# A change to a kernel

A Trainium2 kernel in Tile. Each change is traced through the code before it is run; then its result is given, and at the end why.

## The inputs

From the reference program:

~~~python
D_MODEL = 1024
BATCH = 1
SEQ = 256
DEPTH = 2
HEAD_DIM = 64
ROT_DIM = HEAD_DIM // 4
ROPE_THETA = 500000.0
BLOCK_Q = 128
NORM_EPS = 1e-6
N_EVEN = (DEPTH + 1) // 2
N_ODD = DEPTH // 2
A_HEADS = 8
A_KV_HEADS = 2
IDX_HEADS = 8
IDX_DIM = 32
IDX_ROT = IDX_DIM // 4
TOPK_MAX = 256
B_HEADS = 8
DILATED_PATTERNS = ((128, 1), (512, 4), (2048, 16))
EVEN_SPLITS = (A_HEADS * HEAD_DIM, A_KV_HEADS * HEAD_DIM, A_KV_HEADS * HEAD_DIM,
               IDX_HEADS * IDX_DIM, IDX_DIM, IDX_HEADS,
               B_HEADS * HEAD_DIM, B_HEADS * HEAD_DIM, B_HEADS * HEAD_DIM)
EVEN_IN = sum(EVEN_SPLITS)
EVEN_MIX = (A_HEADS + B_HEADS) * HEAD_DIM
C_HEADS = 8
C_NOPE = 64
C_ROPE = 32
C_V = 64
Q_LORA = 256
KV_LORA = 128
D_RNN = 512
RG_BLOCKS = 8
RG_BW = D_RNN // RG_BLOCKS
CONV_W = 4
RG_C = 8.0
ODD_SPLITS = (Q_LORA, KV_LORA, C_ROPE, D_RNN, D_RNN)
ODD_IN = sum(ODD_SPLITS)
ODD_MIX = C_HEADS * C_V + D_RNN
D_FF = 3584
N_EXPERTS = 8
TOP_K = 2
D_FF_EXPERT = 3584
~~~

The reference program's inputs, by name, type and shape:

~~~text
x: float32 [1, 256, 1024]
ev_norm_mix: float32 [1, 1024]
ev_w_in: float32 [1, 1024, 2600]
ev_w_out: float32 [1, 1024, 1024]
ev_norm_ffn: float32 [1, 1024]
ffn_w_gate: float32 [1, 1024, 3584]
ffn_w_up: float32 [1, 1024, 3584]
ffn_w_down: float32 [1, 3584, 1024]
od_norm_mix: float32 [1, 1024]
od_w_in: float32 [1, 1024, 1440]
mla_q_norm: float32 [1, 256]
mla_w_uq: float32 [1, 256, 768]
mla_kv_norm: float32 [1, 128]
mla_w_ukv: float32 [1, 128, 1024]
rg_conv_w: float32 [1, 4, 512]
rg_conv_b: float32 [1, 512]
rg_w_a: float32 [1, 8, 64, 64]
rg_b_a: float32 [1, 512]
rg_w_x: float32 [1, 8, 64, 64]
rg_b_x: float32 [1, 512]
rg_lambda: float32 [1, 512]
od_w_out: float32 [1, 1024, 1024]
od_norm_ffn: float32 [1, 1024]
moe_router: float32 [1, 1024, 8]
moe_w_gate: float32 [1, 8, 1024, 3584]
moe_w_up: float32 [1, 8, 1024, 3584]
moe_w_down: float32 [1, 8, 3584, 1024]
final_norm: float32 [1024]
~~~

## The kernel

This version passes the check below. Parts that the changes do not touch are left out, as marked.

~~~python
from contextlib import ExitStack
import numpy as np
import concourse.bass as bass
import concourse.tile as tile
from concourse import mybir
F32 = mybir.dt.float32
F32R = mybir.dt.float32r
BF16 = mybir.dt.bfloat16
I32 = mybir.dt.int32
AF = mybir.ActivationFunctionType
ALU = mybir.AluOpType
AXX = mybir.AxisListType.X
PSUM = bass.MemoryType.PSUM
P = 128
S = 256
NT = 2
D = 1024
KD = 8
FF = 3584
NC = 7
NE = 8
CAP = 128
EPS = 1e-6
NEG = -1e30
PICKED = -3e38
TOPK = 64
AHEAD = 3
DEBUG = {}
CF = {}
# ... lines 30 to 33 left out
CF_W = _o
CE = {}
# ... lines 36 to 39 left out
CE_W = _o
CB = {}
# ... lines 42 to 45 left out
CB_W = _o
SV = {}
# ... lines 48 to 52 left out
SV_W = _o
def trunk(tc, I, out):
    nc = tc.nc
    ctx = ExitStack()
    with ctx:
        glob = ctx.enter_context(tc.tile_pool(name="glob", bufs=1))
        tiny = ctx.enter_context(tc.tile_pool(name="tiny", bufs=2))
        rawp = ctx.enter_context(tc.tile_pool(name="rawp", bufs=6))
        wp = ctx.enter_context(tc.tile_pool(name="wp", bufs=4))
        pb = ctx.enter_context(tc.tile_pool(name="pb", bufs=2, space=PSUM))
        ps = ctx.enter_context(tc.tile_pool(name="ps", bufs=4, space=PSUM))
        xs = glob.tile([P, NT, D], F32, name="xs")
        cf = glob.tile([P, CF_W], F32, name="cf")
        nc.sync.dma_start(xs[:, :, 0:512], I["x"][0])
        nc.sync.dma_start(cf, I["cf"])
        sv = glob.tile([P, SV_W], F32, name="sv")
        nc.sync.dma_start(xs[:, :, 512:1024], I["x"][1])
        nc.sync.dma_start(sv, I["sv"])
        cb = glob.tile([P, CB_W], BF16, name="cb")
        def c_f(n):
            return cf[:, CF[n][0]:CF[n][1]]
        def c_b(n):
            return cb[:, CB[n][0]:CB[n][1]]
        def c_s(n):
            return sv[:, SV[n][0]:SV[n][1]]
        idn = c_f("idn")
        sq = glob.tile([P, 512], BF16, name="sq")
        ones = glob.tile([P, P], F32, name="ones")
# ... lines 81 to 83 left out
        def pstile(w=512):
            return ps.tile([P, 512], F32, name="pst", tag="pst")[:, :w]
        def load(src, w, parts=1):
            t = rawp.tile([P, 4096], F32, name="raw", tag="raw")
            n = w // parts
            for i in range(0, w, n):
                nc.sync.dma_start(t[:, i:i + n], src[:, i:i + n])
            return t
        def carve(*shapes):
            t = rawp.tile([P, 4096], F32, name="raw", tag="raw")
            o, r = 0, []
            for sh in shapes:
                n = int(np.prod(sh))
                a = t[:, o:o + n]
                o += n
                names = "abcd"[:len(sh)]
                if len(sh) > 1:
                    a = a.rearrange(f"p ({' '.join(names)}) -> p {' '.join(names)}",
                                    **{names[i]: sh[i] for i in range(1, len(sh))})
                r.append(a)
            return r
        def split(src, w):
            h = wp.tile([P, 1024], F32R, name="wH", tag="wH")
            l = wp.tile([P, 1024], F32R, name="wL", tag="wL")
            nc.scalar.activation(h[:, :w], src, AF.Copy)
            nc.vector.tensor_tensor(l[:, :w], src, h[:, :w].bitcast(F32), op=ALU.subtract)
            return h[:, :w], l[:, :w]
        class Direct:
            def chunk(self, src, widths):
                self.raw, self.at = load(src, sum(widths)), 0
            def next(self, w):
                self.at += w
                return split(self.raw[:, self.at - w:self.at], w)
        class Stream:
            def __init__(self):
                self.plan, self.ready, self.made = [], [], 0
            def chunk(self, src, widths, parts=1):
                o = 0
                for w in widths:
                    self.plan.append((src if o == 0 else None, sum(widths), o, w, parts))
                    o += w
            def fill(self):
                while len(self.ready) <= AHEAD and self.made < len(self.plan):
                    src, total, o, n, parts = self.plan[self.made]
                    if src is not None:
                        self.raw = load(src, total, parts)
                    self.ready.append(split(self.raw[:, o:o + n], n))
                    self.made += 1
            def next(self, w):
                self.fill()
                r = self.ready.pop(0)
                assert r[0].shape[-1] == w
                return r
        ws = Stream()
        for n, w in (("w_idx", 592), ("w_qa", 1024), ("w_kva", 1024), ("w_qb", 1024), ("w_kb", 1024), ("w_vb", 1024)):
            ws.chunk(I[n], [w] * (2 if n == "w_kva" else 4), 4 if n in ("w_idx", "w_qa") else 1)
        for n in range(2):
            ws.chunk(I["w_eo"][n], [1024] * 4)
        for c in range(NC + 1):
            if c < NC:
                ws.chunk(I["f_gu"][2 * c], [1024] * 4)
                ws.chunk(I["f_gu"][2 * c + 1], [1024] * 4)
            if c > 0:
                ws.chunk(I["f_d"][c - 1], [1024] * 4)
        ws.chunk(I["w_c"], [832] * 4)
        ws.chunk(I["w_xr"], [1024] * 4)
        ws.chunk(I["w_uqkv"], [768, 768, 1024])
        ws.chunk(I["w_gr"], [1024] * 4)
        for n in range(2):
            ws.chunk(I["w_oo"][n], [1024] * 4)
        for j in range(NE * NC + 1):
            if j < NE * NC:
                ws.chunk(I["m_g"][j // NC, j % NC], [1024] * 4)
                ws.chunk(I["m_u"][j // NC, j % NC], [1024] * 4)
            if j > 0:
                ws.chunk(I["m_d"][(j - 1) // NC, (j - 1) % NC], [1024] * 4)
        later = tc.keep_in_program_order
        def behind(ins, prev):
            tc.add_manual_dep(ins.ins, prev.ins.name,
                              mybir.DependencyInfo(mybir.DependencyClass.NoSync, mybir.DependencyReason.DATA),
                              reason="order")
            return ins
        def mm3(group, w, prev=None):
            ins = []
            for o, a, b, st, sp in group:
                ins.append(nc.tensor.matmul(o, a[0], b[0], start=st, stop=False))
                ins.append(nc.tensor.matmul(o, a[w], b[1 - w], start=False, stop=False))
            for o, a, b, st, sp in group:
                ins.append(nc.tensor.matmul(o, a[1 - w], b[w], start=False, stop=sp))
            if prev is not None:
                for i in ins:
                    behind(i, prev)
        def rsqrt_mean(ss, n, width):
            q = tiny.tile([P, n], F32, name="rq", tag=f"rq{n}")
            nc.vector.tensor_scalar(q, ss, 1.0 / width, EPS, op0=ALU.mult, op1=ALU.add)
            i1 = tiny.tile([P, n], I32, name="ri", tag=f"ri{n}")
            nc.vector.tensor_scalar(i1, q.bitcast(I32), 1, None, op0=ALU.logical_shift_right)
            y = tiny.tile([P, n], F32, name="ry", tag=f"ry{n}")
            nc.vector.tensor_scalar(y.bitcast(I32), i1, -1.0, float(0x5F3759DF), op0=ALU.mult, op1=ALU.add)
            qh = tiny.tile([P, n], F32, name="rh", tag=f"rh{n}")
            nc.vector.tensor_scalar(qh, q, -0.5, None, op0=ALU.mult)
            t = tiny.tile([P, n], F32, name="rt", tag=f"rt{n}")
            for _ in range(3):
                for j in range(n):
                    c = slice(j, j + 1)
                    nc.vector.scalar_tensor_tensor(t[:, c], y[:, c], qh[:, c], y[:, c], op0=ALU.mult, op1=ALU.mult)
                for j in range(n):
                    c = slice(j, j + 1)
                    nc.vector.scalar_tensor_tensor(y[:, c], t[:, c], 1.5, y[:, c], op0=ALU.add, op1=ALU.mult)
            return y
        def sumsq(src, scratch, dst):
            later(nc.scalar.activation(scratch, src, AF.Square, accum_out=dst))
        def trans_split(src, ks, gain, H, L):
            for k0 in range(ks.start, ks.stop, 2):
                n = min(2, ks.stop - k0)
                pt = pstile().rearrange("p (k t) -> p k t", k=2)
                for k in range(n):
                    for tt in range(NT):
                        last = nc.tensor.transpose(pt[:, k, tt * P:(tt + 1) * P], src(k0 + k, tt), idn)
                if gain is None:
                    nc.scalar.activation(H[:, k0:k0 + n, :], pt[:, :n, :], AF.Copy)
                    nc.vector.tensor_tensor(L[:, k0:k0 + n, :], pt[:, :n, :],
                                            H[:, k0:k0 + n, :].bitcast(F32), op=ALU.subtract)
                else:
                    for k in range(n):
                        g = gain[:, k0 + k:k0 + k + 1]
                        nc.scalar.activation(H[:, k0 + k, :], pt[:, k, :], AF.Copy, scale=g)
                        nc.vector.scalar_tensor_tensor(L[:, k0 + k, :], pt[:, k, :], g,
                                                       H[:, k0 + k, :].bitcast(F32),
                                                       op0=ALU.mult, op1=ALU.subtract)
            return last
        class Norm:
            def __init__(self, gain, pool=None, fp=None):
                self.gain, self.fp = gain, fp
                self.ss = tiny.tile([P, 2, NT], F32, name="ss", tag="ss")
                if fp is None:
                    self.H = pool.tile([P, KD, S], F32R, name="hTH", tag="hTH")
                    self.L = pool.tile([P, KD, S], F32R, name="hTL", tag="hTL")
            def half(self, n, squares=True):
                ks = range(4 * n, 4 * n + 4)
                def src(k, tt):
                    return xs[:, tt, k * P:(k + 1) * P]
                if self.fp is None:
                    last = trans_split(src, ks, self.gain, self.H, self.L)
                else:
                    for k in range(ks.start, ks.stop, 2):
                        pt = pstile().rearrange("p (k t) -> p k t", k=2)
                        for i in range(2):
                            for tt in range(NT):
                                last = nc.tensor.transpose(pt[:, i, tt * P:(tt + 1) * P], src(k + i, tt), idn)
                        g = [self.gain[:, k + i:k + i + 1] for i in range(2)]
                        nc.scalar.activation(self.fp[:, k, :], pt[:, 0, :], AF.Copy, scale=g[0])
                        nc.vector.tensor_scalar(self.fp[:, k + 1, :], pt[:, 1, :], g[1], None, op0=ALU.mult)
                    self.more(n)
                if squares:
                    self.squares(n)
                return last
            def squares(self, n):
                for tt in range(NT):
                    sumsq(xs[:, tt, n * 512:(n + 1) * 512], sq, self.ss[:, n, tt:tt + 1])
            def rstd(self):
                t = tiny.tile([P, NT], F32, name="sst", tag="sst")
                later(nc.vector.tensor_tensor(t, self.ss[:, 0, :], self.ss[:, 1, :], op=ALU.add))
                return rsqrt_mean(t, NT, D)
        def spread(r, pool):
            rb = pool.tile([P, S], F32, name="rb", tag="rb")
            pt = pstile(S)
            for tt in range(NT):
                dg = pool.tile([P, P], F32, name="dg", tag="dg", bufs=2)
                nc.vector.tensor_scalar(dg, idn, r[:, tt:tt + 1], None, op0=ALU.mult)
                nc.tensor.matmul(pt[:, tt * P:(tt + 1) * P], ones, dg, start=True, stop=True)
            nc.scalar.activation(rb, pt, AF.Copy)
            return rb
        def proj_tok(n, H, L, evac, hook=None):
            pts = [pstile(), pstile()]
            kp = 4 if n <= 256 else 2
            for k0 in range(0, KD, kp):
                wH, wL = ws.next(kp * n)
                group = []
                for k in range(k0, k0 + kp):
                    m = slice((k - k0) * n, (k - k0 + 1) * n)
                    for tt in range(NT):
                        c = slice(tt * P, (tt + 1) * P)
                        group.append((pts[tt][:, :n], (H[:, k, c], L[:, k, c]), (wH[:, m], wL[:, m]),
                                      k == 0, k == KD - 1))
                mm3(group, 1)
                if hook is not None and k0 + kp == KD // 2:
                    hook()
            for tt in range(NT):
                evac(tt, pts[tt][:, :n])
        def prod_ch(o, H, L):
            wH, wL = ws.next(1024)
            mm3([(o, (wH[:, k * P:(k + 1) * P], wL[:, k * P:(k + 1) * P]), (H[:, k, :], L[:, k, :]),
                  k == 0, k == KD - 1) for k in range(KD)], 0)
        def out_proj(H, L, norm):
            for n in range(2):
                def ev(tt, p, n=n):
                    d = xs[:, tt, n * 512:(n + 1) * 512]
                    nc.vector.tensor_tensor(d, d, p, op=ALU.add)
                proj_tok(512, H, L, ev, (lambda: norm.half(0)) if n == 1 else None)
            norm.half(1)
        def rope(t, nh, hd, off, half, cc, ss, pool):
            w = 2 * half
            cc = cc.rearrange("p (t w) -> p t w", t=NT)
            ss = ss.rearrange("p (t w) -> p t w", t=NT)
            for tt in range(NT):
                a = pool.tile([P, nh, w], F32, name="rpa", tag="rpa", bufs=1)
                b = pool.tile([P, nh, w], F32, name="rpb", tag="rpb", bufs=1)
                x = t[:, tt, :, off:off + w]
                cB = cc[:, tt, None, :].to_broadcast([P, nh, w])
                s1 = ss[:, tt, None, 0:half].to_broadcast([P, nh, half])
                s2 = ss[:, tt, None, half:w].to_broadcast([P, nh, half])
                nc.vector.tensor_tensor(a, x, cB, op=ALU.mult)
                nc.vector.tensor_tensor(b[:, :, 0:half], x[:, :, half:w], s1, op=ALU.mult)
                nc.vector.tensor_tensor(b[:, :, half:w], x[:, :, 0:half], s2, op=ALU.mult)
                done = nc.vector.tensor_tensor(x, a, b, op=ALU.add)
            return done
        class Unit:
            def __init__(self, b, qT, kT, masks, va, cnt, o, pool, pairs=False):
                self.b, self.ns, self.w = b, b + 1, (b + 1) * P
                self.qT, self.kT, self.masks, self.va, self.cnt = qT, kT, masks, va, cnt
                self.o, self.pool, self.pairs = o, pool, pairs
            def scores(self):
                w = self.w
                sc = pb.tile([P, 2, 512], F32, name="pbt", tag="pbt")
                sc = sc.rearrange("p a (h s) -> p (a h) s", h=2)[:, :, :w]
                for h in range(4):
                    nc.tensor.matmul(sc[:, h, :], self.qT(h), self.kT(h)[:, :w], start=True, stop=False)
                    for i, (m, c0, c1) in enumerate(self.masks):
                        nc.tensor.matmul(sc[:, h, c0:c1], idb, m, start=False, stop=i == len(self.masks) - 1)
                mx = tiny.tile([P, 4], F32, name="mx", tag="mx")
                nc.vector.tensor_reduce(mx, sc, axis=AXX, op=ALU.max, negate=True)
                self.e = self.pool.tile([P, 4, S], F32, name="pe", tag="pe")
                for h in range(4):
                    nc.scalar.activation(self.e[:, h, :w], sc[:, h, :], AF.Exp, bias=mx[:, h:h + 1])
            def turn(self):
                self.pT = self.pool.tile([P, 2, 4, P], F32, name="pT", tag="pT")
                for st in range(self.ns):
                    tp = pstile().rearrange("p (h q) -> p h q", h=4)
                    for h in range(4):
                        nc.tensor.transpose(tp[:, h, :], self.e[:, h, st * P:(st + 1) * P], idn)
                    if self.cnt is None:
                        self.copy = nc.scalar.activation(self.pT[:, st], tp, AF.Copy)
                    else:
                        j = self.b + st
                        m = self.cnt[:, None, j * P:(j + 1) * P].to_broadcast([P, 4, P])
                        nc.vector.tensor_tensor(self.pT[:, st], tp, m, op=ALU.mult)
            def values(self):
# ... lines 332 to 336 left out
                rc = tiny.tile([P, 4], F32, name="rc", tag="rc")
                nc.vector.reciprocal(rc, ov[:, :, 64])
                for a in range(2 if self.pairs else 1):
                    n = 2 if self.pairs else 4
                    h = slice(a * n, (a + 1) * n)
                    nc.vector.tensor_tensor(self.o[:, a] if self.pairs else self.o, ov[:, h, 0:64],
                                            rc[:, h, None].to_broadcast([P, n, 64]), op=ALU.mult)
        def attend(units, after, before={}):
            n = len(units)
            for i in range(n + 2):
                if i in before:
# ... lines 348 to 356 left out
        def transposes(dst, blocks, rows=P):
            for i in range(0, len(blocks), 4):
                n = min(4, len(blocks) - i)
                tp = pstile()
                for j in range(n):
                    nc.tensor.transpose(tp[:rows, j * P:(j + 1) * P], blocks[i + j], idn)
                nc.scalar.activation(dst[:, i * P:(i + n) * P], tp[:rows, :n * P], AF.Copy)
        hs_ = ExitStack()
        hp = hs_.enter_context(tc.tile_pool(name="hp", bufs=1, reuse_waits="tile"))
        with ExitStack() as ph:
            ev = ph.enter_context(tc.tile_pool(name="ev", bufs=1, reuse_waits="tile"))
            ew = ph.enter_context(tc.tile_pool(name="ew", bufs=2, reuse_waits="tile"))
# ... lines 369 to 371 left out
            def c_e(n):
                return ce[:, CE[n][0]:CE[n][1]]
# ... lines 374 to 381 left out
            rm8 = tiny.tile([P, NT], F32, name="rm8", tag="rm8")
# ... lines 383 to 385 left out
            def copy_to(t, scale):
                def f(tt, p):
                    nc.scalar.activation(t[:, tt, :], p, AF.Copy, scale=scale[:, tt:tt + 1])
                return f
            ki4 = ev.tile([P, NT, 4, 32], F32, name="ki4")
            wi = tiny.tile([P, NT, 8], F32, name="wi", tag="wi")
            mA = [ev.tile([P, S], BF16, name=f"mA{b}")[:, :(b + 1) * P] for b in range(NT)]
            def rope_qk(t, nh):
                rope(t.rearrange("p t (h d) -> p t h d", d=64), nh, 64, 0, 8, c_e("ccA"), c_e("ssA"), ew)
            def turn4(dst, t):
                transposes(dst.rearrange("p a t -> p (a t)"),
                           [t[:, tt, a * P:(a + 1) * P] for a in range(4) for tt in range(NT)])
            def post_idx():
                rope(idx[:, :, 0:288].rearrange("p t (h d) -> p t h d", d=32), 9, 32, 0, 4,
                     c_e("ccI"), c_e("ssI"), ew)
                nc.vector.tensor_copy(ki4, idx[:, :, None, 256:288].to_broadcast([P, NT, 4, 32]))
                nc.vector.tensor_scalar(wi, idx[:, :, 288:296], 8.0 ** -0.5, None, op0=ALU.mult)
                transposes(qiT.rearrange("p a t -> p (a t)"),
                           [idx[:, tt, a * P:(a + 1) * P] for a in range(2) for tt in range(NT)])
                transposes(kiT, [ki4[:, tt].rearrange("p a d -> p (a d)") for tt in range(NT)])
            def indexer(b):
                w = (b + 1) * P
                acc = ew.tile([P, S], F32, name="acc", tag="acc")
                cbias = c_e("cb")[:, S - w:S]
                for h in range(4):
# ... lines 411 to 415 left out
                    rl = ew.tile([P, 2, S], F32, name="rl", tag="rl")
# ... lines 417 to 422 left out
                for r in range(TOPK // 8):
                    m8 = tiny.tile([P, 8], F32, name="m8", tag="m8")
                    nc.vector.max(m8, cur)
                    nxt = ew.tile([P, S], F32, name="wk", tag="wk")[:, :w]
                    nc.vector.match_replace(out=nxt, in_to_replace=m8, in_values=cur, imm_value=PICKED)
                    cur = nxt
                mm = ew.tile([P, S], F32, name="mm", tag="wk")[:, :w]
                nc.vector.tensor_scalar(mm, cur, PICKED, NEG, op0=ALU.not_equal, op1=ALU.mult)
                nc.vector.tensor_tensor(mA[b], mm, cbias, op=ALU.add)
            def ev_kv(tt, p):
                r = rm[:, tt:tt + 1]
                nc.scalar.activation(ka[:, tt, :], p[:, 0:128], AF.Copy, scale=r)
                nc.scalar.activation(vaA[:, tt, :, 0:64], p[:, 128:256].rearrange("p (n d) -> p n d", n=2), AF.Copy,
                                     scale=r)
            def ev_vb(tt, p):
                nc.scalar.activation(vaB[:, tt, :, 0:64], p.rearrange("p (n d) -> p n d", n=8), AF.Copy,
                                     scale=rm[:, tt:tt + 1])
# ... lines 440 to 451 left out
            transposes(kaT, [ka[:, tt, :] for tt in range(NT)])
            proj_tok(512, hH, hL, copy_to(kb, rm))
            rope_qk(qb, 8)
            turn4(qbT, qb)
            proj_tok(512, hH, hL, ev_vb)
            rope_qk(kb, 8)
            turn4(kbT, kb)
            def unit_a(b, n):
                w, q, r = (b + 1) * P, slice(b * P, (b + 1) * P), slice(n * 64, (n + 1) * 64)
                ov = o[:, b, 0:512].rearrange("p (i n d) -> p i n d", n=2, d=64)[:, :, n, :]
                return Unit(b, lambda h: qaT[r, h, q], lambda h: kaT[r, :], [(mA[b], 0, w)],
                            lambda h, st: vaA[:, st, n, :], None, ov, ew)
            def unit_b(b, hg):
                q = slice(b * P, (b + 1) * P)
                mk = [(c_b("tri"), 0, P)] if b == 0 else [(c_b("mB"), 0, S)]
                def hd(h):
                    return hg * 4 + (0, 2, 1, 3)[h]
                def pr(h):
                    hh = hd(h)
                    return slice((hh % 2) * 64, (hh % 2) * 64 + 64), hh // 2
                ov = o[:, b, 512 + hg * 256:512 + (hg + 1) * 256].rearrange("p (i n d) -> p n i d", n=2, d=64)
                return Unit(b, lambda h: qbT[pr(h)[0], pr(h)[1], q], lambda h: kbT[pr(h)[0], pr(h)[1], :],
                            mk, lambda h, st: vaB[:, st, hd(h), :], c_e("cnt"), ov, ew, pairs=True)
            oH = ev.tile([P, KD, S], F32R, name="oH")
            oL = ev.tile([P, KD, S], F32R, name="oL")
            def o_split(ks):
                return lambda: trans_split(lambda k, tt: o[:, tt, k * P:(k + 1) * P], ks, None, oH, oL)
            attend([unit_a(b, n) for b in range(NT) for n in range(2)]
                   + [unit_b(b, hg) for hg in range(2) for b in range(NT)],
                   {4: o_split(range(0, 4)), 6: o_split(range(4, 6)), 7: o_split(range(6, 8))})
            lam = c_s("lam")
            nl = glob.tile([P, 4], F32, name="nl")
            later(nc.vector.tensor_scalar(nl, lam, -1.0, None, op0=ALU.mult))
            ab = glob.tile([P, 4], F32, name="ab")
            nc.vector.tensor_tensor(ab, lam, nl, op=ALU.min)
            ex = glob.tile([P, 4], F32, name="ex")
            nc.scalar.activation(ex, ab, AF.Exp)
            s_ = glob.tile([P, 4], F32, name="lm_s")
            nc.vector.tensor_scalar(s_, ex, 2.0, None, op0=ALU.add)
            nc.vector.reciprocal(s_, s_)
            nc.vector.tensor_tensor(s_, s_, ex, op=ALU.mult)
            s2 = glob.tile([P, 4], F32, name="lm_s2")
            nc.vector.tensor_tensor(s2, s_, s_, op=ALU.mult)
            pl = glob.tile([P, 4], F32, name="pl")
            nc.vector.memset(pl, 1.0 / 17.0)
            for d in (15, 13, 11, 9, 7, 5, 3, 1):
                nc.vector.tensor_tensor(pl, pl, s2, op=ALU.mult)
                nc.vector.tensor_scalar(pl, pl, 1.0 / d, None, op0=ALU.add)
            nc.vector.tensor_tensor(pl, pl, s_, op=ALU.mult)
            nc.vector.tensor_scalar(nl, nl, 0.0, None, op0=ALU.max)
            nc.vector.scalar_tensor_tensor(pl, pl, 2.0, nl, op0=ALU.mult, op1=ALU.add)
            sp4 = glob.tile([P, 4], F32, name="sp4")
            sm4 = glob.tile([P, 4], F32, name="sm4")
            nc.vector.tensor_scalar(sp4, pl, 4.0, None, op0=ALU.mult)
            nc.vector.tensor_scalar(sm4, pl, -4.0, None, op0=ALU.mult)
            hb = glob.tile([P, 8], F32, name="hb")
            nc.vector.tensor_scalar(hb, sv[:, SV["ba"][0]:SV["bx"][1]], 0.5, None, op0=ALU.mult)
            norm = Norm(c_s("g_ef"), hp)
            out_proj(oH, oL, norm)
            if "ev" in DEBUG:
                nc.sync.dma_start(DEBUG["ev"].rearrange("t p d -> p t d"), xs)
        with ExitStack() as ph:
            ff = ph.enter_context(tc.tile_pool(name="ff", bufs=1, reuse_waits="tile"))
            fw = ph.enter_context(tc.tile_pool(name="fw", bufs=2, reuse_waits="tile"))
            hH, hL, rm = norm.H, norm.L, norm.rstd()
            rb = None
            y = []
            for tt in range(NT):
                y.append(pb.tile([P, 2, 512], F32, name=f"y{tt}", tag="pbt"))
            def ff_down(c, aH, aL):
                for f in range(4):
                    wH, wL = ws.next(1024)
                    group = []
                    for tt in range(NT):
                        t = slice(tt * P, (tt + 1) * P)
                        for n in range(2):
                            m = slice(n * 512, (n + 1) * 512)
                            group.append((y[tt][:, n, :], (aH[:, f, t], aL[:, f, t]), (wH[:, m], wL[:, m]),
                                          c == 0 and f == 0, c == NC - 1 and f == 3))
                    mm3(group, 1)
            pend = None
            for c in range(NC):
                aH = fw.tile([P, 4, S], F32R, name="aH", tag="aH")
                aL = fw.tile([P, 4, S], F32R, name="aL", tag="aL")
                for f in range(4):
                    gu = pstile().rearrange("p (a t) -> p a t", a=2)
                    for j in range(2):
                        prod_ch(gu[:, j, :], hH, hL)
                    if rb is None:
                        rb = spread(rm, ff)
                    sg = fw.tile([P, S], F32, name="sg", tag="sg")
                    su = fw.tile([P, S], F32, name="su", tag="su")
                    nc.vector.tensor_tensor(sg, gu[:, 0, :], rb, op=ALU.mult)
                    nc.scalar.activation(sg, sg, AF.Silu)
                    nc.vector.tensor_tensor(su, gu[:, 1, :], rb, op=ALU.mult)
                    nc.vector.tensor_tensor(sg, sg, su, op=ALU.mult)
                    nc.scalar.activation(aH[:, f, :], sg, AF.Copy)
                    nc.vector.tensor_tensor(aL[:, f, :], sg, aH[:, f, :].bitcast(F32), op=ALU.subtract)
                if pend is not None:
                    ff_down(*pend)
                pend = (c, aH, aL)
            ff_down(*pend)
            norm = Norm(c_s("g_om"), hp)
            for n in range(2):
                for tt in range(NT):
                    d = xs[:, tt, n * 512:(n + 1) * 512]
                    nc.vector.tensor_tensor(d, d, y[tt][:, n, :], op=ALU.add)
                norm.half(n)
            if "ff" in DEBUG:
                nc.sync.dma_start(DEBUG["ff"].rearrange("t p d -> p t d"), xs)
        mo = ctx.enter_context(tc.tile_pool(name="mo", bufs=1, side="right", reuse_waits="tile"))
        with ExitStack() as ph:
            od = ph.enter_context(tc.tile_pool(name="od", bufs=1, reuse_waits="tile"))
            ow = ph.enter_context(tc.tile_pool(name="ow", bufs=2, reuse_waits="tile"))
            cq, qf, kf = carve((NT, 416), (NT, 8, 96), (NT, 8, 96))
            gr, xr, cn, bdo = carve((4, S), (4, 3 + S), (NT, 384), (1024,))
            bd = bdo.rearrange("p (a j c) -> p a j c", a=2, j=4)
            nc.gpsimd.dma_start(bd, I["bd"])
            nc.gpsimd.memset(xr[:, :, 0:3], 0.0)
            hH, hL, rm = norm.H, norm.L, norm.rstd()
            def proj_ch(dst, hfs):
                for hf in hfs:
                    pt = pstile().rearrange("p (a t) -> p a t", a=2)
                    for f2 in range(2):
                        prod_ch(pt[:, f2, :], hH, hL)
                    if not rb:
                        rb.append(spread(rm, od))
                    nc.vector.tensor_tensor(dst[:, hf * 2:hf * 2 + 2, :], pt, rb[0][:, None, :].to_broadcast([P, 2, S]),
                                            op=ALU.mult)
            def copy_cq(tt, p):
                nc.scalar.activation(cq[:, tt, :], p, AF.Copy, scale=rm[:, tt:tt + 1])
            rb = []
            proj_tok(416, hH, hL, copy_cq)
            ss2 = tiny.tile([P, NT, 2], F32, name="ss2", tag="ss2")
            for tt in range(NT):
# ... lines 587 to 595 left out
            cHL = od.tile([P, 6, S], F32R, name="cHL", tag="cHL")
            cH, cL = cHL[:, 0:3, :], cHL[:, 3:6, :]
            trans_split(lambda k, tt: cn[:, tt, k * P:(k + 1) * P], range(3), sv[:, SV["g_q"][0]:SV["g_kv"][1]], cH, cL)
            vC = od.tile([P, NT, 8, 65], F32, name="vC")
            nc.gpsimd.memset(vC[:, :, :, 64:65], 1.0)
            for hg in range(2):
                uH, uL = ws.next(768)
                for tt in range(NT):
                    pt = pstile(384)
                    t = slice(tt * P, (tt + 1) * P)
                    mm3([(pt, (cH[:, k, t], cL[:, k, t]),
                          (uH[:, k * 384:(k + 1) * 384], uL[:, k * 384:(k + 1) * 384]), k == 0, k == 1)
                         for k in range(2)], 1)
                    nc.scalar.activation(qf[:, tt, hg * 4:hg * 4 + 4, :], pt.rearrange("p (h d) -> p h d", d=96),
                                         AF.Copy, scale=96.0 ** -0.5)
            uH, uL = ws.next(1024)
            for hg in range(2):
                for tt in range(NT):
                    pt = pstile()
                    t = slice(tt * P, (tt + 1) * P)
                    m = slice(hg * 512, (hg + 1) * 512)
                    mm3([(pt, (cH[:, 2, t], cL[:, 2, t]), (uH[:, m], uL[:, m]), True, True)], 1)
                    p4 = pt.rearrange("p (h d) -> p h d", d=128)
                    nc.scalar.activation(kf[:, tt, hg * 4:hg * 4 + 4, 0:64], p4[:, :, 0:64], AF.Copy)
# ... lines 620 to 624 left out
            for j in range(4):
                def cw(i):
                    return sv[:, SV["cw"][0] + i * 4 + j:SV["cw"][0] + i * 4 + j + 1]
                nc.scalar.activation(xc[:, j, :], xr[:, j, 0:S], AF.Identity, scale=cw(0),
                                     bias=c_s("cbias")[:, j:j + 1])
                for i in range(1, 4):
                    behind(nc.vector.scalar_tensor_tensor(xc[:, j, :], xr[:, j, i:i + S], cw(i), xc[:, j, :],
                                                          op0=ALU.mult, op1=ALU.add), roped)
            proj_ch(gr, (0,))
            qT, kT = carve((8, S), (8, S))
            def turn_qk(hg):
                h = range(hg * 4, hg * 4 + 4)
                for t_, s_ in ((qT, qf), (kT, kf)):
                    transposes(t_[0:96, hg * 4:hg * 4 + 4].rearrange("p a t -> p (a t)"),
                               [s_[:, tt, i, :] for i in h for tt in range(NT)], rows=96)
            def second():
                proj_ch(gr, (1,))
                gates()
                turn_qk(1)
            trd = mo.tile([P, 2, 4, S], F32, name="trd", tag="hnH")
            tr, den = trd[:, 0], trd[:, 1]
            def gates():
                for g, dst in ((0, tr), (1, ti)):
                    for j2 in range(2):
                        pt = pstile().rearrange("p (a t) -> p a t", a=2)
                        for a in range(2):
                            j = j2 * 2 + a
                            nc.tensor.matmul(pt[:, a, :], bd[:, g, j, :], xc[:, j, :], start=True, stop=True)
                            nc.scalar.activation(dst[:, j, :], pt[:, a, :], AF.Tanh, scale=0.5,
                                                 bias=hb[:, g * 4 + j:g * 4 + j + 1])
# ... lines 655 to 659 left out
            oH = hp.tile([P, KD, S], F32R, name="oH", tag="hTH")
            oL = hp.tile([P, KD, S], F32R, name="oL", tag="hTL")
            o = bdo.rearrange("p (t d) -> p t d", t=NT)
            def unit_c(b, hg):
                q = slice(b * P, (b + 1) * P)
                ov = o[:, b, hg * 256:(hg + 1) * 256].rearrange("p (i d) -> p i d", d=64)
                return Unit(b, lambda h: qT[0:96, hg * 4 + h, q], lambda h: kT[0:96, hg * 4 + h, :],
                            [(c_b("tri"), b * P, (b + 1) * P)],
                            lambda h, st: vC[:, st, hg * 4 + h, :], None, ov, ow)
            def o_split(ks):
                return lambda: trans_split(lambda k, tt: o[:, tt, k * P:(k + 1) * P], ks, None,
                                           oH[:, 4:8, :], oL[:, 4:8, :])
            units = [unit_c(b, hg) for hg in range(2) for b in range(NT)]
            attend(units,
                   {1: o_split(range(0, 2)), 3: o_split(range(2, 4))}, {1: second})
            for j in range(4):
                d, t = den[:, j, :], ti[:, j, :]
                nc.vector.tensor_scalar(d, th[:, j, :], 1.0, None, op0=ALU.add)
                nc.vector.reciprocal(d, d)
                nc.vector.scalar_tensor_tensor(d, th[:, j, :], 0.5, d, op0=ALU.mult, op1=ALU.mult)
                nc.vector.scalar_tensor_tensor(t, t, 1.0, xc[:, j, :], op0=ALU.add, op1=ALU.mult)
            q = behind(nc.scalar.activation(den, den, AF.Sqrt), units[-1].copy)
            behind(nc.scalar.activation(gr, gr, AF.Gelu_apprx_tanh), q)
            hs = xr[:, :, 0:S]
            for j in range(4):
                nc.vector.tensor_tensor(ti[:, j, :], ti[:, j, :], den[:, j, :], op=ALU.mult)
                nc.vector.tensor_tensor_scan(hs[:, j, :], av[:, j, :], ti[:, j, :], 0.0, op0=ALU.mult, op1=ALU.add)
                nc.vector.tensor_tensor(hs[:, j, :], hs[:, j, :], gr[:, j, :], op=ALU.mult)
            nc.scalar.activation(oH[:, 0:4, :], hs, AF.Copy)
            nc.vector.tensor_tensor(oL[:, 0:4, :], hs, oH[:, 0:4, :].bitcast(F32), op=ALU.subtract)
            hnT, gb, hn = carve((KD, S), (D,), (D,))
            nc.gpsimd.dma_start(gb, I["g_of"].to_broadcast([P, D]))
            norm = Norm(c_s("g_of"), fp=hnT)
            hnH = mo.tile([P, NT, D], F32R, name="hnH", tag="hnH")
            hnL = mo.tile([P, NT, D], F32R, name="hnL")
            rt = c_s("rt").rearrange("p (k e) -> p k e", k=KD)
            def more(n):
                for k in range(4 * n, 4 * n + 4):
                    for tt in range(NT):
                        nc.tensor.matmul(lps[:, tt, 0:NE], hnT[:, k, tt * P:(tt + 1) * P], rt[:, k, :],
                                         start=k == 0, stop=k == KD - 1)
                c = slice(n * 512, (n + 1) * 512)
                for tt in range(NT):
                    t = hn[:, tt * 512:(tt + 1) * 512]
                    later(nc.vector.tensor_tensor(t, xs[:, tt, c], gb[:, c], op=ALU.mult))
                    nc.scalar.activation(hnH[:, tt, c], t, AF.Copy)
                    nc.vector.tensor_tensor(hnL[:, tt, c], t, hnH[:, tt, c].bitcast(F32), op=ALU.subtract)
            norm.more = more
            pts = [pb.tile([P, 2, 512], F32, name=f"op{n}", tag="pbt") for n in range(2)]
            lps = None
            for a in (1, 0):
                for n in range(2):
                    for k0 in range(4 * a, 4 * a + 4, 2):
                        turned = None
                        if a == 0 and n == 1 and k0 == 2:
                            lps = pb.tile([P, 2, 512], F32, name="lps", tag="pbt")
                            turned = norm.half(0)
                        wH, wL = ws.next(1024)
                        group = []
                        for k in range(k0, k0 + 2):
                            m = slice((k - k0) * 512, (k - k0 + 1) * 512)
                            for tt in range(NT):
                                c = slice(tt * P, (tt + 1) * P)
                                group.append((pts[n][:, tt, :], (oH[:, k, c], oL[:, k, c]), (wH[:, m], wL[:, m]),
                                              k == 4, k == 3))
                        mm3(group, 1, turned)
                    if a == 0:
                        for tt in range(NT):
                            d = xs[:, tt, n * 512:(n + 1) * 512]
                            nc.vector.tensor_tensor(d, d, pts[n][:, tt, :], op=ALU.add)
            norm.half(1)
            if "od" in DEBUG:
                nc.sync.dma_start(DEBUG["od"].rearrange("t p d -> p t d"), xs)
        hs_.close()
        with ExitStack() as ph:
            mw = ph.enter_context(tc.tile_pool(name="mw", bufs=2, reuse_waits="tile"))
            lg = mo.tile([P, NT, 16], F32, name="lg")
            nc.vector.memset(lg, PICKED)
            nc.vector.tensor_copy(lg[:, :, 0:NE], lps[:, :, 0:NE])
            top = mo.tile([P, NT, 8], F32, name="top")
            wk = mo.tile([P, NT, 16], F32, name="wk")
            sel = mo.tile([P, NT, NE], F32, name="sel")
            selb = mo.tile([P, NT, NE], BF16, name="selb")
            gate = mo.tile([P, NT, NE], F32, name="gate")
            den = mo.tile([P, NT], F32, name="den")
            two = mo.tile([P, NT, 8], F32, name="two")
            nc.vector.memset(two, 3.0e38)
# ... lines 747 to 753 left out
            posp = mo.tile([P, NT, NE], F32, name="posp")
            for tt in range(NT):
                pt = pstile(NE)
                nc.tensor.matmul(pt, c_b("low"), selb[:, tt, :], start=True, stop=tt == 0)
                if tt == 1:
                    nc.tensor.matmul(pt, c_b("ones"), selb[:, 0, :], start=False, stop=True)
                nc.vector.scalar_tensor_tensor(posp[:, tt, :], pt, 1.0, sel[:, tt, :], op0=ALU.add, op1=ALU.mult)
            pt = pstile(NE)
            for tt in range(NT):
                nc.tensor.matmul(pt, c_b("ones"), selb[:, tt, :], start=tt == 0, stop=tt == 1)
            mc = mo.tile([P, 1], F32, name="mc")
            nc.vector.tensor_reduce(mc, pt, axis=AXX, op=ALU.max)
            mci = mo.tile([P, 1], I32, name="mci")
            nc.vector.tensor_copy(mci, mc)
            nm = mo.tile([P, NT], F32, name="nm")
            rm = norm.rstd()
            def gates():
                nc.vector.scalar_tensor_tensor(nm, top[:, :, 0], -1.0, rm, op0=ALU.mult, op1=ALU.mult)
                for tt in range(NT):
                    r, b = rm[:, tt:tt + 1], nm[:, tt:tt + 1]
                    nc.scalar.activation(gate[:, tt, :], lg[:, tt, 0:8], AF.Exp, bias=b, scale=r)
                    nc.scalar.activation(den[:, tt:tt + 1], top[:, tt, 1:2], AF.Exp, bias=b, scale=r)
                nc.vector.tensor_scalar(den, den, 1.0, None, op0=ALU.add)
                nc.vector.reciprocal(den, den)
                nc.vector.tensor_tensor(gate, gate, sel, op=ALU.mult)
                nc.vector.tensor_tensor(gate, gate, den[:, :, None].to_broadcast([P, NT, NE]), op=ALU.mult)
            def onehot(pos, n=2):
                Se = mw.tile([P, NT, 2, P], F32R, name="Se", tag="Se")
                for tt in range(NT):
                    for i in range(n):
                        nc.vector.tensor_scalar(Se[:, tt, i, :], c_f("iota"), pos[:, tt, i:i + 1], None, op0=ALU.is_equal)
                return Se[:, :, 0:n, :]
            def gather(out_, Se, n=2, first=False):
                xH = mw.tile([P, KD, 2, P], F32R, name="xH", tag="xH")
                xL = mw.tile([P, KD, 2, P], F32R, name="xL", tag="xL")
                ST = mw.tile([P, 2, NT, P], F32R, name="ST", tag="ST")
                rs = tiny.tile([P, 2], F32, name="rs", tag="rc")
                out_.extend((xH[:, :, i, :], xL[:, :, i, :], ST[:, i], rs[:, i:i + 1]) for i in range(n))
                for src, dst in ((hnH, xH), (hnL, xL)):
                    for k0 in range(0, KD, 2):
                        pt = pstile().rearrange("p (k i j) -> p k i j", k=2, i=2)[:, :, 0:n, :]
                        for k in range(2):
                            c = slice((k0 + k) * P, (k0 + k + 1) * P)
                            for tt in range(NT):
                                nc.tensor.matmul(pt[:, k], src[:, tt, c], Se[:, tt], start=tt == 0, stop=tt == 1)
                        if first and dst is xL:
                            nc.vector.tensor_copy(dst[:, k0:k0 + 2, 0:n, :], pt)
                        else:
                            nc.scalar.activation(dst[:, k0:k0 + 2, 0:n, :], pt, AF.Copy)
                        yield
# ... lines 804 to 815 left out
            def ffn_in(ws, xH, xL, rs, between=None):
# ... lines 817 to 827 left out
                h = mw.tile([P, 512], F32, name="h", tag="h")
# ... lines 829 to 831 left out
            def flip(h):
                tp = pstile().rearrange("p (f j) -> p f j", f=4)
                for f in range(4):
                    nc.tensor.transpose(tp[:, f, :], h[:, f * P:(f + 1) * P], idn)
                aH = mw.tile([P, 4, P], F32R, name="aH", tag="aH", bufs=1)
                aL = mw.tile([P, 4, P], F32R, name="aL", tag="aL", bufs=1)
                nc.scalar.activation(aH, tp, AF.Copy)
                nc.vector.tensor_tensor(aL, tp, aH.bitcast(F32), op=ALU.subtract)
                return aH, aL
            def ffn_out(ws, aH, aL, y, first, last):
                for f in range(4):
                    wH, wL = ws.next(1024)
                    mm3([(y[:, n, :], (aH[:, f, :], aL[:, f, :]),
                          (wH[:, n * 512:(n + 1) * 512], wL[:, n * 512:(n + 1) * 512]),
                          first and f == 0, last and f == 3) for n in range(2)], 1)
            def y_split(y):
                yy = rawp.tile([P, 4, 1024], F32R, name="yy", tag="raw")
                yH, yL = (yy[:, i, :].rearrange("p (n c) -> p n c", n=2) for i in range(2))
                for n in range(2):
                    nc.scalar.activation(yH[:, n, :], y[:, n, :], AF.Copy)
                    nc.vector.tensor_tensor(yL[:, n, :], y[:, n, :], yH[:, n, :].bitcast(F32), op=ALU.subtract)
                return yH, yL
            def combine(yH, yL, gcol, ST):
                for tt in range(NT):
                    for n in range(2):
                        pt = pstile()
                        nc.tensor.matmul(pt, ST[:, tt, :], yH[:, n, :], start=True, stop=False)
                        nc.tensor.matmul(pt, ST[:, tt, :], yL[:, n, :], start=False, stop=True)
                        d = xs[:, tt, n * 512:(n + 1) * 512]
                        nc.vector.scalar_tensor_tensor(d, pt, gcol[:, tt, :], d, op0=ALU.mult, op1=ALU.add)
# ... lines 862 to 869 left out
            for e, c in steps + [(NE, 0)]:
                act = {}
                def between():
                    if done is not None:
                        combine(*done)
                    if prev is not None:
                        act["a"] = flip(prev[0])
                    next(steps_, None)
                    next(steps_, None)
# ... lines 879 to 892 left out
                if c == 0:
                    y = pb.tile([P, 2, 512], F32, name="y", tag="pbt")
# ... lines 895 to 898 left out
            route = mo.tile([P, NT, 2, NE], F32, name="route")
# ... lines 900 to 902 left out
            with tc.If(cnt > CAP):
                with tc.tile_pool(name="dr", bufs=1, space=bass.MemoryType.DRAM) as dr:
                    rd = dr.tile([NE, P, NT, 2], F32, name="rd")
                    for e in range(NE):
                        nc.sync.dma_start(rd[e], route[:, :, :, e])
                    with tc.For_i(0, NE, 1) as e:
                        re = tiny.tile([P, NT, 2], F32, name="re", tag="mx")
                        nc.sync.dma_start(re, rd[bass.ds(e, 1)].rearrange("a p t g -> (a p) t g"))
                        def w(n, c):
                            return I[n][bass.ds(e, 1), c].rearrange("a p n -> (a p) n")
# ... lines 913 to 916 left out
                        y = pb.tile([P, 2, 512], F32, name="y", tag="pbt")
                        for c in range(NC):
                            dw = Direct()
                            def take():
                                dw.chunk(w("m_u", c), [1024] * 4)
# ... lines 922 to 928 left out
            ss = tiny.tile([P, NT, 2], F32, name="ssf", tag="ssf")
            for tt in range(NT):
                for n in range(2):
                    sumsq(xs[:, tt, n * 512:(n + 1) * 512], sq, ss[:, tt, n:n + 1])
                t = tiny.tile([P, 1], F32, name="st", tag="st")
# ... lines 934 to 939 left out
def _rope_table(rot):
    half = rot // 2
    inv = (1.0 / (np.float32(500000.0) ** (np.arange(half, dtype=np.float32) * np.float32(2.0 / rot)))).astype(np.float32)
    ang = (np.arange(S, dtype=np.float32)[:, None] * inv[None, :]).astype(np.float32)
    c, s = np.cos(ang.astype(np.float64)), np.sin(ang.astype(np.float64))
    cc = np.concatenate([c, c], 1).astype(np.float32).reshape(NT, P, rot).transpose(1, 0, 2).reshape(P, -1)
    ss = np.concatenate([-s, s], 1).astype(np.float32).reshape(NT, P, rot).transpose(1, 0, 2).reshape(P, -1)
    return cc, ss
# ... lines 948 to 952 left out
    def put(n, v):
        if n in CF:
            cf[:, CF[n][0]:CF[n][1]] = v
        else:
            ce[:, CE[n][0]:CE[n][1]] = v
    def putb(n, v):
        cb[:, CB[n][0]:CB[n][1]] = v
# ... lines 960 to 976 left out
def _layout(inp):
    g = {k: np.asarray(v) for k, v in inp.items()}
    def kt(w):
        k, n = w.shape
        return np.ascontiguousarray(w.reshape(k // P, P, n).transpose(1, 0, 2).reshape(P, -1))
    def ch(w):
        n = w.shape[1]
        return np.ascontiguousarray(
            w.reshape(KD, P, n // 512, 4, P).transpose(2, 1, 3, 0, 4).reshape(n // 512, P, 4096))
    def col(v):
        return v.reshape(-1, P).T
    A = {}
# ... lines 989 to 1035 left out
def kernel(**inputs):
    import concourse.bacc as bacc
    from concourse.bass_utils import run_bass_kernel_spmd
    A = _layout(inputs)
    nc = bacc.Bacc("TRN2", target_bir_lowering=False, num_devices=1)
    I = {}
    arrays = {}
    for n, a in A.items():
        arrays["in_" + n] = np.ascontiguousarray(a)
        I[n] = nc.dram_tensor("in_" + n, a.shape, mybir.dt.from_np(a.dtype), kind="ExternalInput").ap()
    out = nc.dram_tensor("out", (1, S, D), F32, kind="ExternalOutput").ap()
# ... lines 1047 to 1051 left out
~~~

## The check

Each version is built for the chip and then run in the instruction-level simulator with its race detector on. The run must end, and the outputs must be finite and agree with the reference within bounds. A version can fail by a data race, a semaphore race, a deadlock, NaN or inf, wrong values, a read of memory that it has not written, or a refusal by the build. The simulator fills memory that was never written with NaN and refuses most reads of bytes that still belong to an earlier tile. Tile gives a tile its slot at its first write; tiles of one tag take their slots in the order in which the code first writes them, while other ready work may be reordered; a deadlock over slots is found when the kernel is built.

## Change 1, to the kernel above

~~~diff
--- before.py
+++ after.py
@@ -122,15 +122,16 @@
                 for w in widths:
                     self.plan.append((src if o == 0 else None, sum(widths), o, w, parts))
                     o += w
-            def fill(self):
-                while len(self.ready) <= AHEAD and self.made < len(self.plan):
+            def fill(self, n=AHEAD + 1):
+                while len(self.ready) < n and self.made < len(self.plan):
                     src, total, o, n, parts = self.plan[self.made]
                     if src is not None:
                         self.raw = load(src, total, parts)
                     self.ready.append(split(self.raw[:, o:o + n], n))
                     self.made += 1
-            def next(self, w):
-                self.fill()
+            def next(self, w, fill=True):
+                if fill:
+                    self.fill()
                 r = self.ready.pop(0)
                 assert r[0].shape[-1] == w
                 return r
@@ -266,7 +267,11 @@
                         c = slice(tt * P, (tt + 1) * P)
                         group.append((pts[tt][:, :n], (H[:, k, c], L[:, k, c]), (wH[:, m], wL[:, m]),
                                       k == 0, k == KD - 1))
-                mm3(group, 1)
+                if k0 + kp < KD:
+                    mm3(group, 1)
+                else:
+                    for tt in range(NT):
+                        mm3(group[tt::NT], 1)
                 if hook is not None and k0 + kp == KD // 2:
                     hook()
             for tt in range(NT):
@@ -527,7 +532,7 @@
                         for n in range(2):
                             m = slice(n * 512, (n + 1) * 512)
                             group.append((y[tt][:, n, :], (aH[:, f, t], aL[:, f, t]), (wH[:, m], wL[:, m]),
-                                          c == 0 and f == 0, c == NC - 1 and f == 3))
+                                          c == 0 and f == 0, False))
                     mm3(group, 1)
             pend = None
             for c in range(NC):
@@ -550,13 +555,20 @@
                 if pend is not None:
                     ff_down(*pend)
                 pend = (c, aH, aL)
-            ff_down(*pend)
             norm = Norm(c_s("g_om"), hp)
+            _, aH, aL = pend
+            wd = [ws.next(1024, f == 0) for f in range(4)]
+            turned = None
             for n in range(2):
+                m = slice(n * 512, (n + 1) * 512)
                 for tt in range(NT):
-                    d = xs[:, tt, n * 512:(n + 1) * 512]
-                    nc.vector.tensor_tensor(d, d, y[tt][:, n, :], op=ALU.add)
-                norm.half(n)
+                    t = slice(tt * P, (tt + 1) * P)
+                    mm3([(y[tt][:, n, :], (aH[:, f, t], aL[:, f, t]), (wd[f][0][:, m], wd[f][1][:, m]), False, f == 3)
+                         for f in range(4)], 1, turned)
+                    nc.vector.tensor_tensor(xs[:, tt, m], xs[:, tt, m], y[tt][:, n, :], op=ALU.add)
+                    if n == 1 and tt == 0:
+                        turned = norm.half(0)
+            norm.half(1)
             if "ff" in DEBUG:
                 nc.sync.dma_start(DEBUG["ff"].rearrange("t p d -> p t d"), xs)
         mo = ctx.enter_context(tc.tile_pool(name="mo", bufs=1, side="right", reuse_waits="tile"))
@@ -722,7 +734,8 @@
                                 c = slice(tt * P, (tt + 1) * P)
                                 group.append((pts[n][:, tt, :], (oH[:, k, c], oL[:, k, c]), (wH[:, m], wL[:, m]),
                                               k == 4, k == 3))
-                        mm3(group, 1, turned)
+                        for g in ([group] if k0 != 2 or n == 0 else [group[0::NT], group[1::NT]]):
+                            mm3(g, 1, turned)
                     if a == 0:
                         for tt in range(NT):
                             d = xs[:, tt, n * 512:(n + 1) * 512]
~~~

### Trace

1. The diff, in order.
 (a) `Stream.fill` gains a parameter `n=AHEAD + 1` (4). The loop test becomes `len(self.ready) < n`. Touches tags `raw` (6 slots), `wH` and `wL` (4 slots each).
 (b) `next` gains `fill=True`, which skips the fill when false.
 (c) `proj_tok`: the last k-group is issued as `group[tt::NT]`, one token tile at a time, into `pts[tt]`.
 (d) `ff_down`: the stop flag becomes `False` throughout.
 (e) The last `ff_down` is unrolled by hand. Four pairs are taken as `wd`, the products run per (n, tt) into `y[tt][:, n, :]`, the residual adds follow, and `norm.half(0)` is placed inside n = 1.
 (f) Odd-layer output projection: the last group of n = 1 is split by tt. Touches `pts[1][:, tt, :]`.

2. Hunk (a), the loop variable. Old text: `while len(self.ready) <= AHEAD and self.made < len(self.plan):`, followed by `src, total, o, n, parts = self.plan[self.made]`. There `n` is the width of a piece and the test does not read it. New text: `while len(self.ready) < n and ...`, followed by the same unpacking line, which is unchanged. Both are one function scope, so the parameter `n` and the unpacked `n` are one name. Does anything restore the 4 after the unpacking? Nothing in the body does. After the first trip the limit is the width of the piece just made.

3. The first call, by hand. `fill` is called with n = 4, ready = 0 and made = 0.
 Trip 1: the test is 0 < 4; the plan entry is `w_idx`, so n = 592; `load` is issued, split 1 is made, ready = 1.
 Trip 2: the test is 1 < 592, true; ready = 2.
 Trip 5: the test is 4 < 592, where the intended limit would have stopped; `w_qa` is loaded and n = 1024.
 The stopping point therefore depends on the length of the plan against the widths.

4. Length of the plan. The first six names give 4 + 4 + 2 + 4 + 4 + 4 = 22 pieces; `w_eo` 8, total 30; the feed-forward 7 × 8 + 7 × 4 = 84, total 114; `w_c` 4, `w_xr` 4, `w_uqkv` 3, `w_gr` 4 and `w_oo` 8, total 137; the experts 56 × 12 = 672, total 809.
 Middle trips: after the `w_c` pieces the limit is 832 with at most 118 ready; after the 768-wide pieces the limit is 768 with about 125 ready. Both tests stay true. The last trips have limit 1024 with 808 ready. The loop ends only by `self.made < len(self.plan)`. All 809 pieces and all 203 loads are emitted into the program at the first fill, before the first streamed matmul. If a left-out line calls `fill` with no argument earlier, the same happens there.

5. Is that only a wasteful order, given that ready work may be reordered? `split` writes `wH` and `wL`, four slots each. The fifth `wH` waits for the release of the first, and that release depends on the first's matmul readers. Those readers stand later in the code, but on another engine and not behind that slot, so the scheduler may still issue them. For the weight tags alone this could drain. The verdict has to come from a tag whose order is fixed against its consumers.

6. Tag `raw` is that tag. `load` and `carve` both use `rawp.tile(..., tag="raw")`, with six slots, and first writes follow code order. Before the change, the odd layer's `cq, qf, kf = carve(...)` had its first write after only a few loads beyond `w_c`. Now all 203 loads precede it. So the write of `cq` by `copy_cq` must come after the first write of every expert load, up to the last `m_d`.
 Can those loads all be served first? Each frees its slot only when its four splits have read it, and each split needs a `wH`/`wL` slot. Those slots free only as matmuls consume earlier pieces.

7. Follow the chain at the odd layer, granting that every earlier stage drains. The `w_c` pieces are consumed by `proj_tok(416, hH, hL, copy_cq)`, whose matmuls need only `hH` and `hL` and PSUM. Its evacuation writes `cq`, a `raw` tile ranked after load 203, so it waits. The pieces of `w_uqkv` are consumed by `mm3([(pt, (cH[:, k, t], ...` where `cH` comes from `trans_split(lambda k, tt: cn[...]`. `cn` is itself a carve of the same tag, so it waits too. The splits of `w_uqkv` hold their `wH` slots and cannot be released.
 Later pieces (`w_gr`, `w_oo`, the experts) come after them in the tag's order, and at most a few fit the remaining slots. Their matmuls need `oH` or `xH`, which depend on the blocked work. So the expert loads never all get slots: six raw slots against 168 expert loads. The carve waits for the loads, the loads for splits, the splits for matmuls, and the matmuls for the carve. This is a cycle that no reordering breaks. Whether the even layer also carves from `rawp` is in left-out lines; that could only bring the block earlier.

8. Hunk (b) and the call `ws.next(1024, f == 0)`. With the intended limit of 4, the f = 0 fill would leave four ready and the other three pops would need none. With 809 made at once the pops return the same pieces in the same order, so `assert r[0].shape[-1] == w` holds. The fault is in slots, not in values or widths.

9. Hunk (c). `group` is appended with tt innermost, so `group[tt::NT]` holds exactly the entries of `pts[tt]`, in ascending k. Start flags occur only at k = 0, in an earlier group, since kp is 4 or 2. The stop sits on k = KD − 1. Each accumulator is its own PSUM bank, so no `first_mm` clears another group's bits. This closes.

10. Hunks (d) and (e). The stop flag moves to the last f of each (n, tt) chain. The Trainium skill's PSUM page says `last_mm` has no observable effect on hardware. The start flag stays at c == 0 and f == 0, and the four new chains pass `False`, adding onto chunks 0 to 5.
 Each `y[tt][:, n, :]` is 512 fp32, one bank, so the vector add on one bank does not collide with matmuls into the next. `norm.half(0)` reads columns 0 to 511 of `xs`, both added by then. `turned` orders only later tensor instructions behind the transposes. All four `wd` pairs are live together, which equals the four slots, and no streamed split need come between them. Nothing fails here on its own.

11. Hunk (f). `k0 != 2 or n == 0` leaves every group whole except k0 = 2 with n = 1. It also catches no a = 1 group, whose k0 is 4 or 6. The slices by parity are the two token tiles. Order within each chain is kept. Closed.

12. Weighing. The shadowed `n` in `fill` is certain on every schedule: the run-ahead is no longer four pieces but the whole plan, and the shared `raw` tag turns that into a slot cycle at the latest at the odd layer's carve. No other hunk yields a fault. The forecast is a deadlock over slots, found when the kernel is built.

Verdict before the run: it deadlocks (chance of passing: 3 in 100).

### Result

The version deadlocked.

~~~text
DeadlockException: Deadlock detected!
Tile raw_260 (needed by I-261, InstDMACopy from kernel.py::90) is waiting for a slot of tag 'raw' (without tag= or offset=, a tile's tag is its name) of pool 'rawp' (bufs=6); all of that tag's slots are held by raw_152, raw_170, raw_188, raw_206, raw_224, raw_242.
Tile wH_162 (needed by I-164, InstActivation from kernel.py::108) is waiting for a slot of tag 'wH' (without tag= or offset=, a tile's tag is its name) of pool 'wp' (bufs=4); all of that tag's slots are held by wH_144, wH_148, wH_154, wH_158.
If the tiles on a line above must be live at the same time, raise bufs= for their tag or give some of them another tag.
  line 1060, in kernel: with tile.TileContext(nc, schedule_with_timeline_sim=True) as tc:
~~~

## Trying a fix

Steps 2 to 7 found this. raw_260 (I-261, the DMA of `load`) waits behind raw_152 to raw_242, and wH_162 behind wH_144 to wH_158: unbounded run-ahead, blocked likely at a left-out even-layer carve. The repair gives the unpacked width its own name, keeping `fill`'s parameter.

~~~diff
--- before.py
+++ after.py
@@ -125,8 +125,8 @@
             def fill(self, n=AHEAD + 1):
                 while len(self.ready) < n and self.made < len(self.plan):
-                    src, total, o, n, parts = self.plan[self.made]
+                    src, total, o, w, parts = self.plan[self.made]
                     if src is not None:
                         self.raw = load(src, total, parts)
-                    self.ready.append(split(self.raw[:, o:o + n], n))
+                    self.ready.append(split(self.raw[:, o:o + w], w))
                     self.made += 1
             def next(self, w, fill=True):
~~~

The limit now stays at `AHEAD + 1`, so each default fill stops at four ready pieces and carves regain their place among the loads. The new exposure is the tail that the deadlock hid: four `wd` pairs occupy all four slots, but their matmuls precede the next fill and need no further piece. The split groups keep start and stop order. Left-out lines that may call `fill` remain the main risk. Chance of passing: 88 in 100.

The patched version passed the check.

The run confirms that the shadowed name was the fault and that no second one lay behind it for the check; the patched version was not run on a chip. The patch cures the fault and gives up no hunk or overlap. "unbounded run-ahead" is loose: the plan's end bounds it. The even-layer carve is a guess at left-out lines. Renaming the parameter would serve too. The regrouped matmuls passed together, so none is proven alone.

## Why change 1 failed

The deciding rule is given with the check: tiles of one tag are first written in code order. Every `carve` tile of tag `raw` therefore ranks behind each load emitted before it, whatever other work is ready. Before the change the loop tested `len(self.ready) <= AHEAD`, a limit that the body never assigns, so unpacking into `n` was harmless.

On a chip. The build stops while the instructions are being ordered, so no program exists and nothing reaches a chip.

The trace in hindsight. The forecast was right. Steps 2 to 4 decided it; 809 pieces and 203 loads recount correctly. Step 6 says each load frees its slot after "its four splits"; that holds for the expert loads it asks about, but not for all 203, since `w_kva` has two and `w_uqkv` three. Step 7 says of later pieces, `w_gr` among them, "Their matmuls need `oH` or `xH`"; `w_gr` goes through `proj_ch`, which reads `hH` and `hL`, and only its evacuation writes the carved `gr`. Neither point breaks the cycle. Step 7 left open whether the even layer blocks sooner. The message points there: the waiting load is likely a feed-forward one, far before the expert loads, though the even-layer carves are left out. The trace named no second fault, and the patched version, which keeps every hunk, passed.

To carry over. When a loop's limit becomes a parameter, check that no assignment in the loop body reuses its name. If the loop allocates from a tag shared with later tiles, count how many first writes now precede theirs.
